# Two transformer layers: gated feed-forward blocks around a three-branch attention mixer

A Trainium2 kernel in raw Bass, and a series of changes to it. Each change is traced through the code, then its result is given.

The kernel streams weight units through three slots of `w_raw`; the scalar engine rounds each to `w_hi`, the vector engine forms the remainder `w_lo`, and the tensor engine multiplies with three products per block. Each layer has two feed-forward parts and a mixer that walks four tiles of heads, with a differential, a forgetting and a stick-breaking attention branch, followed by a gated tail and an output projection. Query, key, probability and output blocks share one buffer `area`, intermediates share `scratch`, and the matmul banks are in `ps`. Every engine runs its own program, and only semaphores order them. `Counts` keeps, per engine, the value that each semaphore must have reached, and `turns` carries these counts through a loop on that engine.

## The inputs

The reference program's inputs, by name, type and shape:

~~~text
x: float32 [1, 512, 1024]
ffn1_norm: float32 [2, 1024]
ffn1_w1: float32 [2, 1024, 2816]
ffn1_w3: float32 [2, 1024, 2816]
ffn1_w2: float32 [2, 2816, 1024]
mix_norm: float32 [2, 1024]
w_in: float32 [2, 1024, 7688]
forget_bias: float32 [2, 8]
diff_lq1: float32 [2, 64]
diff_lk1: float32 [2, 64]
diff_lq2: float32 [2, 64]
diff_lk2: float32 [2, 64]
diff_subln: float32 [2, 128]
proj_a: float32 [2, 512, 1024]
proj_b: float32 [2, 512, 1024]
proj_c: float32 [2, 512, 1024]
w_out: float32 [2, 1024, 1024]
ffn2_norm: float32 [2, 1024]
ffn2_w1: float32 [2, 1024, 2816]
ffn2_w3: float32 [2, 1024, 2816]
ffn2_w2: float32 [2, 2816, 1024]
final_norm: float32 [1024]
~~~

## The kernel

This version passes the check below. Parts that the changes do not touch are left out, as marked.

~~~python
from contextlib import ExitStack, contextmanager
import math
import numpy as np
import concourse.bass as bass
from concourse import mybir
F32 = mybir.dt.float32
F32R = mybir.dt.float32r
BF16 = mybir.dt.bfloat16
F16 = mybir.dt.float16
ACT = mybir.ActivationFunctionType
ALU = mybir.AluOpType
AX_X = mybir.AxisListType.X
P = 128
D_MODEL, SEQ, DEPTH, D_FF = 1024, 512, 2, 2816
HEAD = 64
N_DIFF, N_FOX, N_SB = 4, 8, 8
EPS, SUBLN_EPS = 1e-6, 1e-5
ND = D_MODEL // P
NF = D_FF // P
NQ = SEQ // P
NT = 4
SCALE = 1.0 / math.sqrt(HEAD)
LN_EXP = "natural_log_exp_and_others"
NEG = -1.0e30
UNIT = 8
SLOTS = 3
QK_TILES = 18
FFN_A_UNITS = 2 * NF + 1
W2_UNITS = 3
HEAD_UNITS = 9
TAIL_UNITS = 9
OUT_UNITS = ND + 1
LAYER_UNITS = 2 * (FFN_A_UNITS + W2_UNITS * ND) + HEAD_UNITS * NT + TAIL_UNITS * ND // 2 + OUT_UNITS
N_UNITS = DEPTH * LAYER_UNITS
assert LAYER_UNITS % SLOTS == 0 and FFN_A_UNITS % SLOTS == 0 and OUT_UNITS % SLOTS == 0
Q_OFF = [P * i * (i + 1) // 2 for i in range(NQ)]
K_OFF = [P * (j * NQ - j * (j - 1) // 2) for j in range(NQ)]
TRI = P * NQ * (NQ + 1) // 2
PT_OFF = K_OFF[:-1] + [K_OFF[-1] + P]
PT_SIZE = TRI + P
WIDE = 2 * P
V_AT = (0, 2 * SEQ, 5 * SEQ, 8 * SEQ)
V_COLS = V_AT[-1]
GAINS = 3 * DEPTH + 1
P_GAIN = 0
P_SUBLN = P_GAIN + GAINS * ND
P_FB = P_SUBLN + DEPTH
P_WF = P_FB + DEPTH
P_END = P_WF + DEPTH * ND * N_FOX
C_IDENT, C_ONES, C_SEL = 0, P, 2 * P
C_MASK = C_SEL + N_FOX + N_DIFF
C_EPS = C_MASK + 4
C_END = C_EPS + 2
R_IDENT, R_CAUSAL, R_STRICT, R_NEGTRI, R_NEGONES, ROUNDED = 0, 1, 2, 3, 4, 5
IN_BF16 = R_NEGTRI
TAIL_ORDER = (1, 2, 0)
ALIBI_L, ALIBI_R = 4 * N_FOX, 5 * N_FOX
def lam_init(layer):
    return 0.8 - 0.6 * math.exp(-0.3 * layer)
# ... lines 60 to 71 left out
    def skip(self, sem, n=1):
        self.more[sem] += n
    def next(self, sem, n=1):
        self.more[sem] += n
        return self.value(sem)
    def peek(self, sem, n=1):
        return self.value(sem, n)
# ... lines 79 to 88 left out
    def turns(self, first, last):
        self.fold()
        with self.eng.Fori(first, last) as i:
            self.read()
            yield i
            self.fold()
        self.read()
def trunk(nc, x, stream, params, lambdas, const, const_r, const_b, out):
    ctx = ExitStack()
    with ctx:
        def sb(name, cols, dt=F32):
            return ctx.enter_context(nc.sbuf_tensor(name, [P, cols], dt))
        O_HI, O_LO = 0, 3 * NT * SEQ
        QK = 2 * O_LO
        PT_HI = QK + QK_TILES * SEQ
        PT_LO = PT_HI + PT_SIZE
        AREA = PT_LO + PT_SIZE
        assert AREA >= NF * 2 * SEQ
        M_HI, M_LO = QK, QK + ND * SEQ
# ... lines 108 to 129 left out
        def g_hi(f):
            return area[:, f * 2 * SEQ:f * 2 * SEQ + SEQ]
        def g_lo(f):
            return area[:, f * 2 * SEQ + SEQ:(f + 1) * 2 * SEQ]
        def half(hd):
            return slice(hd * HEAD, (hd + 1) * HEAD)
        def qk_tile(n):
            return area[:, QK + n * SEQ:QK + (n + 1) * SEQ]
        def q_twice(branch, hd):
            return qk_tile(branch % 2 * 8 + hd)
        def k_both(branch, hd):
            return qk_tile(branch % 2 * 8 + 2 + hd)
        def q_rest(branch, hd):
            return qk_tile(16 + hd if branch == 2 else branch * 8 + 4 + hd)
        def k_bias(branch, hd):
            return qk_tile(branch * 8 + 6 + hd)
        run_rounded = q_rest(0, 0)
        def val(branch, part):
            at = V_AT[branch] + part * (V_AT[branch + 1] - V_AT[branch]) // 2
            return v_area[:, at:at + (V_AT[branch + 1] - V_AT[branch]) // 2]
        def val_block(branch, head, part, j):
            at = j * P if branch == 0 else j * 3 * HEAD + head * HEAD
            return val(branch, part)[:, at:at + P]
        def tile(k):
            return scratch[:, k * SEQ:(k + 1) * SEQ]
        def first_square(d):
            return (tile(4), tile(6), bias_l[:], rstd[:])[d % 4]
        prob = [scratch[:, 2 * SEQ:2 * SEQ + TRI], scratch[:, 2 * SEQ + TRI:2 * SEQ + 2 * TRI]]
        acc = tile(7)
        ps = ctx.enter_context(nc.psum_tensor("ps", [P, 8, SEQ], F32))
        AUX, OB, SB0 = 2, 3, 4
        def slot(w, k, b=0):
            return w[:, (k * UNIT + b) * P:(k * UNIT + b + 1) * P]
# ... lines 163 to 165 left out
        def sem(name):
            return ctx.enter_context(nc.semaphore(name))
        x_landed = [sem(f"x_landed{k}") for k in range(2)]
        small_landed = sem("small_landed")
        const_set = sem("const_set")
        landed = [sem(f"landed{k}") for k in range(SLOTS)]
        w_hi_set = sem("w_hi_set")
        w_set = sem("w_set")
        unit_done = sem("unit_done")
        vec_done = sem("vec_done")
        act_done = sem("act_done")
        zeros_set = sem("zeros_set")
        h_set = sem("h_set")
        sq_set = sem("sq_set")
        acc_set = sem("acc_set")
        u_hi_set = sem("u_hi_set")
        u_set = sem("u_set")
        ms_set = sem("ms_set")
        rstd_set = sem("rstd_set")
        gate_in = sem("gate_in")
        gate_out = sem("gate_out")
        up_set = sem("up_set")
        hid_set = sem("hid_set")
        g_hi_set = sem("g_hi_set")
        g_set = sem("g_set")
# ... lines 191 to 230 left out
        def _(sp):
            half = ND * SEQ // 2
            sp.dma_start(par[:], params).then_inc(x_landed[0], 16)
            sp.dma_start(cst[:], const).then_inc(x_landed[0], 16)
            sp.dma_start(h[:, 0:half], x[:, 0:half]).then_inc(x_landed[0], 16)
            counts = Counts(sp, [w_set])
            def load(unit, k):
                sp.dma_start(w_raw[:, k * UNIT * P:(k + 1) * UNIT * P], stream[unit, :, :]).then_inc(landed[k], 16)
            load(0, 0)
            sp.dma_start(h[:, half:], x[:, half:]).then_inc(x_landed[1], 16)
            load(1, 1)
            load(2, 2)
            sp.dma_start(scratch[:, 0:ROUNDED * P], const_r).then_inc(small_landed, 16)
            sp.dma_start(scratch[:, 1024:1024 + 2 * SEQ], const_b).then_inc(small_landed, 16)
            sp.dma_start(scratch[:, 5 * SEQ:6 * SEQ], lambdas).then_inc(small_landed, 16)
            with counts.turns(0, N_UNITS // SLOTS) as i:
                for k in range(SLOTS):
                    sp.wait_ge(w_set, counts.next(w_set))
                    sp.dma_start(w_raw[:, k * UNIT * P:(k + 1) * UNIT * P],
                                 stream[bass.ds(i * SLOTS + SLOTS + k, 1), :, :].rearrange("a p n -> p (a n)")
                                 ).then_inc(landed[k], 16)
            for d in range(ND):
                sp.wait_ge(y_set, d + 1)
                sp.dma_start(out[:, d * SEQ:(d + 1) * SEQ], tile(d)).then_inc(stored, 16)
            sp.wait_ge(stored, 16 * ND)
            for k in range(SLOTS):
                sp.wait_ge(landed[k], 16 * (N_UNITS // SLOTS + 1))
        @block.gpsimd
        def _(pool):
            pool.memset(v_area[:].bitcast(F32), 0.0).then_inc(zeros_set, 1)
        @block.tensor
        def _(pe):
            c = Counts(pe, [w_set, u_set, acc_set, rstd_set, up_set, g_set, h_set, wf_set, staged,
                            rows_set, qk_set, v_set, exp_set, prob_set, pt_set, o_sq, o_rstd, o_set,
                            tail_read, m_set])
            def three(dst, hi, lo, x_hi, x_lo, start, stop, **kw):
                pe.matmul(dst, hi, x_hi, start=start, stop=False, **kw)
                pe.matmul(dst, hi, x_lo, start=False, stop=False, **kw)
                return pe.matmul(dst, lo, x_hi, start=False, stop=stop, **kw)
            def u(k):
                return u_hi[:, k * SEQ:(k + 1) * SEQ], u_lo[:, k * SEQ:(k + 1) * SEQ]
            def u_unit(bank, k, part=(0, UNIT), first=False):
                if part[0] == 0:
                    pe.wait_ge(w_set, c.next(w_set))
                for b in range(*part):
                    if first:
                        pe.wait_ge(u_set, c.next(u_set))
                    last = three(ps[:, bank, :], slot(w_hi, k, b), slot(w_lo, k, b), *u(b),
                                 start=b == 0, stop=b == UNIT - 1)
                return last
# ... lines 281 to 311 left out
            def forget():
                pe.wait_ge(const_set, 2)
                pe.wait_ge(wf_set, c.next(wf_set))
                for k in range(ND):
                    at = PT_HI + k * P
                    last = three(ps[:, AUX, :], area[:, at:at + P], area[:, at + ND * P:at + ND * P + P], *u(k),
                                 start=k == 0, stop=k == ND - 1)
                last.then_inc(forget_mm, 1)
                pe.wait_ge(rstd_set, c.next(rstd_set))
            def scores(branch, hd):
# ... lines 322 to 330 left out
            def turn_probs(buf):
                for i in range(NQ):
                    pe.wait_ge(prob_set, c.next(prob_set))
                    for j in range(i + 1):
                        at = Q_OFF[i] + j * P
                        last = pe.transpose(ps[:, SB0 + j, (i - j) * P:(i - j + 1) * P], prob[buf][:, at:at + P], ident)
                last.then_inc(probs_turned, 1)
            def turn_values(st):
                for j in range(NQ):
                    last = pe.transpose(ps[:, AUX, j * P:(j + 1) * P], tile(st)[:, j * P:(j + 1) * P], ident)
                last.then_inc(turned, 1)
# ... lines 342 to 345 left out
            def weighted(branch, head, first, final):
                if first:
                    pe.wait_ge(v_set, c.next(v_set))
                    pe.wait_ge(o_set, c.next(o_set))
                for j in range(NQ):
                    pe.wait_ge(pt_set, c.next(pt_set))
                    v_hi, v_lo = (val_block(branch, head, p, j) for p in range(2))
                    n, w_hi_j, w_lo_j = wide_keys(j)
                    last = three(ps[:, OB, SEQ - n:SEQ], v_hi, v_lo, w_hi_j, w_lo_j,
                                 start=first and j == 0, stop=final and j == NQ - 1)
                if final:
                    last.then_inc(o_mm, 1)
            def stick_scores(hd):
                k = k_both(2, hd)
                for j in range(NQ):
                    pe.matmul(stick_bank(j)[:, 0:P], ident_b, strict_b, start=True, stop=True)
                for j in range(NQ):
                    m, n = slice(j * P, (j + 1) * P), max(WIDE, (NQ - j) * P)
                    dst = ps[:, SB0 + j, 0:n]
                    pe.matmul(dst, k[:, m], q_twice(2, hd)[:, SEQ - n:], start=False, stop=False,
                              skip_group_check=True)
                    pe.matmul(dst, k[:, m], q_rest(2, hd)[:, SEQ - n:], start=False, stop=True,
                              skip_group_check=True).then_inc(score_set, 1)
# ... lines 369 to 378 left out
                            last.then_inc(stick_set, 1)
            def diff_norm(bank=AUX):
                pe.wait_ge(o_sq, c.next(o_sq))
                pe.matmul(ps[:, bank, :], ones, tile(7), start=True, stop=True).then_inc(o_ms, 1)
            def unit(k, first_block=0, end=UNIT, first=False):
                last = u_unit(k % 2, k % SLOTS, (first_block, end), first)
                if end == UNIT:
                    last.then_inc(unit_done, 1)
            def rest_of_tile(unit):
                pe.wait_ge(staged, c.next(staged, 2))
                unit(0, 0, 3)
                turn_values(0)
                unit(0, 3, 7)
                turn_probs(1)
                unit(0, 7)
                unit(1, 0, 2)
                weighted(1, 1, False, True)
                pe.wait_ge(rows_set, c.next(rows_set, 2))
                pe.wait_ge(qk_set, c.next(qk_set, 2))
                scores(0, 0)
                unit(1, 2, 7)
                pe.wait_ge(exp_set, c.next(exp_set, NQ))
                scores(0, 1)
                c.skip(exp_set, NQ)
                unit(1, 7)
            def heads(before):
                if before:
                    rest_of_tile(unit)
                    pe.wait_ge(staged, c.next(staged))
                    unit(2)
                    turn_probs(0)
                else:
                    unit(0, first=True)
                    sum_of_squares()
                    forget()
                    unit(1)
                    pe.wait_ge(staged, c.next(staged))
                    unit(2)
                pe.wait_ge(staged, c.next(staged))
                unit(3, 0, 3)
                if before:
                    weighted(0, 0, True, True)
                unit(3, 3, 5)
                if before:
                    diff_norm()
                pe.wait_ge(qk_set, c.next(qk_set, 2))
                stick_scores(0)
                unit(3, 5)
                pe.wait_ge(staged, c.next(staged))
                unit(4, 0, 6)
                if before:
                    pe.wait_ge(o_rstd, c.next(o_rstd))
                turn_values(0)
                stick_sums()
                unit(4, 6)
                pe.wait_ge(staged, c.next(staged))
                unit(5, 0, 3)
                weighted(2, 0, True, False)
                stick_scores(1)
                unit(5, 3)
                pe.wait_ge(staged, c.next(staged))
                unit(6, 0, 7)
                stick_sums()
                unit(6, 7)
                pe.wait_ge(staged, c.next(staged))
                unit(7, 0, 4)
                weighted(2, 1, False, True)
                pe.wait_ge(rows_set, c.next(rows_set))
                pe.wait_ge(qk_set, c.next(qk_set, 2))
                scores(1, 0)
                turn_values(1)
                unit(7, 4)
                pe.wait_ge(staged, c.next(staged))
                unit(8, 0, 2)
                turn_probs(0)
                unit(8, 2)
                weighted(1, 0, True, False)
                pe.wait_ge(rows_set, c.next(rows_set))
                scores(1, 1)
                c.skip(exp_set, 2 * NQ)
            def mixer():
                heads(False)
                with c.turns(1, NT) as _t:
                    heads(True)
                def gate(k, first_block=0, end=UNIT):
                    last = u_unit(k, k, (first_block, end))
                    if end == UNIT:
                        last.then_inc(unit_done, 1)
                rest_of_tile(gate)
                pe.wait_ge(v_set, c.peek(v_set))
                gate(2, 0, 5)
                turn_probs(0)
                gate(2, 5, 7)
                weighted(0, 0, True, True)
                gate(2, 7)
                diff_norm(SB0)
                c.skip(o_rstd)
                tail()
            def branch_products(k0, b0, banks, waits):
                for n, branch in enumerate(TAIL_ORDER):
                    if branch == 0:
                        pe.wait_ge(o_set, c.peek(o_set))
                    pe.wait_ge(tail_read, c.peek(tail_read, waits[n]))
                    for k in range(NT):
                        b = b0 + n * NT + k
# ... lines 484 to 492 left out
            def tail():
                def products():
                    branch_products(0, 0, (5, 6, 3), (9, 2, 3))
                    branch_products(1, 4, (7, 4, 5), (7, 12, 12 + 1))
                def gates(before):
                    for k in range(3):
                        pe.wait_ge(tail_read, c.peek(tail_read, before + k))
                        u_unit(k, k).then_inc(unit_done, 1)
                with c.turns(0, ND // 2 - 1) as _i:
# ... lines 502 to 508 left out
                def out_blocks(d, blocks):
                    for b in blocks:
                        if d == 0:
                            pe.wait_ge(m_set, c.next(m_set))
                        last = three(ps[:, 6 + d % 2, :], slot(w_hi, d % SLOTS, b), slot(w_lo, d % SLOTS, b),
                                     area[:, M_HI + b * SEQ:M_HI + (b + 1) * SEQ],
                                     area[:, M_LO + b * SEQ:M_LO + (b + 1) * SEQ], start=b == 0, stop=b == UNIT - 1)
                    return last
                for d in range(2):
                    pe.wait_ge(h_set, c.next(h_set))
                    pe.wait_ge(tail_read, c.peek(tail_read, (2, 7)[d]))
                    pe.wait_ge(w_set, c.next(w_set))
                    out_blocks(d, range(UNIT - 1))
# ... lines 522 to 533 left out
        SQ = tile(5)
        def times(gain):
            return par[:, bass.ds(gain, 1)]
        wf_bank = area[:, PT_HI:PT_HI + 2 * ND * P]
        def neg_max(buf, i):
            return stat[:, 4 * buf + i:4 * buf + i + 1]
# ... lines 540 to 552 left out
        def half_tile(hd):
            return ps[:, AUX, :].rearrange("p (j e) -> p j e", j=NQ)[:, :, hd * HEAD:(hd + 1) * HEAD]
        def half_val(branch, hd, part):
            at = 2 * hd * HEAD
            return val(branch, part).rearrange("p (j e) -> p j e", j=NQ)[:, :, at:at + HEAD]
        @block.scalar
        def _(act):
            c = Counts(act, [*landed, unit_done, act_done, h_set, ms_set, gate_in, hid_set, forget_in,
                             staged, turned, score_set, max_set, probs_turned, sp_set, stick_set, o_mm, o_ms,
                             o_norm, tail_read, m_mid])
            def hi(dst, src):
                return act.activation(dst, src, ACT.Copy)
            def split(k, after=True):
                if after:
                    act.wait_ge(unit_done, c.next(unit_done))
                act.wait_ge(landed[k], c.next(landed[k], 16))
                hi(w_hi[:, k * UNIT * P:(k + 1) * UNIT * P], w_raw[:, k * UNIT * P:(k + 1) * UNIT * P]
                   ).then_inc(w_hi_set, 1)
# ... lines 571 to 584 left out
            def hidden(at, k0, k1):
# ... lines 586 to 589 left out
                act.wait_ge(hid_set, c.next(hid_set))
                hi(area[:, bass.ds(at, SEQ)], tile(3)).then_inc(g_hi_set, 1)
            def ffn(gain):
                norm()
# ... lines 594 to 604 left out
            def forget(layer):
                for k in range(ND):
                    dst = wf_bank[:, k * P:(k + 1) * P].rearrange("p (r n) -> p r n", n=N_FOX)
                    last = hi(dst, wf_source(layer, k))
                last.then_inc(wf_hi_set, 1)
                norm()
                split_qk(2, 0, 0)
                act.wait_ge(forget_in, c.next(forget_in))
                act.activation(tile(2), tile(3), ACT.Abs).then_inc(act_done, 1)
                act.wait_ge(act_done, c.next(act_done))
                act.activation(tile(2), tile(2), ACT.Exp, scale=-1.0).then_inc(act_done, 1)
                act.wait_ge(act_done, c.next(act_done))
                act.activation(tile(2), tile(2), ACT.Ln, bias=1.0).then_inc(forget_out, 1)
                act.wait_ge(forget_in, c.next(forget_in))
                hi(run_rounded, tile(4)).then_inc(forget_out, 1)
            def split_qk(branch, which, k):
                split(k % SLOTS)
                qk_hi(branch, which, k)
            def qk_hi(branch, which, k):
                act.wait_ge(staged, c.next(staged))
                for hd in range(2):
                    src = tile(k % 2)[half(hd), :]
                    if which == 0:
                        hi(q_twice(branch, hd)[half(1 - hd), :], src)
                        last = hi(q_twice(branch, hd)[half(hd), :], src)
                    else:
                        last = hi(k_both(branch, hd)[half(hd), :], src)
                        if branch != 2:
                            last = hi(k_bias(branch, hd)[half(hd), :], src)
                last.then_inc(qk_hi_set, 1)
# ... lines 635 to 639 left out
            def turned_hi():
                act.wait_ge(probs_turned, c.next(probs_turned))
                for j in range(NQ):
                    hi(keys(PT_HI, j), ps[:, SB0 + j, 0:(NQ - j) * P]).then_inc(pt_hi_set, 1)
            def stick_logs():
                for step in range(NQ + 2):
# ... lines 646 to 656 left out
            def softplus_hi():
                for j in range(NQ):
                    act.wait_ge(sp_set, c.next(sp_set))
                    hi(keys(PT_HI, j), key_block(1, j)).then_inc(pt_hi_set, 1)
            def stick_weights():
                for j in range(NQ):
                    act.wait_ge(stick_set, c.next(stick_set))
                    act.activation(key_block(0, j), stick_bank(j), ACT.Exp).then_inc(act_done, 1)
                for j in range(NQ):
                    act.wait_ge(act_done, c.next(act_done))
                    hi(keys(PT_HI, j), key_block(0, j)).then_inc(pt_hi_set, 1)
            def values_hi(branch):
                act.wait_ge(turned, c.next(turned))
                if branch == 0:
                    hi(val(0, 0), ps[:, AUX, :]).then_inc(v_hi_set, 1)
                else:
                    for hd in range(2):
                        hi(half_val(branch, hd, 0), half_tile(hd)).then_inc(v_hi_set, 1)
            def output_hi(branch, t):
                at = (t + branch * NT) * SEQ + O_HI
                if branch == 0:
                    act.wait_ge(o_norm, c.next(o_norm))
                    hi(area[:, bass.ds(at, SEQ)], tile(7)).then_inc(o_hi_set, 1)
                else:
                    act.wait_ge(o_mm, c.next(o_mm))
                    hi(area[:, bass.ds(at, SEQ)], ps[:, OB, :]).then_inc(o_hi_set, 1)
            def output_square():
                act.wait_ge(o_mm, c.next(o_mm))
                act.activation(tile(7), ps[:, OB, :], ACT.Square).then_inc(o_sq, 1)
# ... lines 686 to 691 left out
            def rest_of_tile(t, project):
                values_hi(0)
                turned_hi()
                split(0)
                c.skip(score_set, NQ)
                exps(0)
                output_hi(1, t - 1)
                c.skip(score_set, NQ)
                exps(1)
                split(1)
                if project:
                    qk_hi(2, 0, 0)
                turned_hi()
            def heads(t, before):
                if before:
                    rest_of_tile(t, project=True)
                    qk_hi(2, 2, 1)
                else:
                    split_qk(2, 2, 1)
                c.skip(staged)
                if before:
                    output_square()
                split(2)
                if before:
                    output_rstd()
                stick_logs()
                softplus_hi()
                if before:
                    output_hi(0, t - 1)
                split(0)
                values_hi(2)
                stick_weights()
                split(1)
                qk_hi(1, 0, 3)
                stick_logs()
                softplus_hi()
                qk_hi(1, 2, 4)
                c.skip(staged)
                split(2)
                stick_weights()
                split(0)
                c.skip(score_set, NQ)
                exps(0)
                output_hi(2, t)
                values_hi(1)
                split(1)
                turned_hi()
                qk_hi(0, 0, 6)
                qk_hi(0, 2, 7)
                c.skip(staged)
                split(2)
                c.skip(score_set, NQ)
                exps(1)
            def mixer(layer, gain):
                forget(layer)
                heads(0, False)
                with c.turns(1, NT) as t:
                    heads(t, True)
                rest_of_tile(NT, project=False)
                output_square()
                split(2)
                output_rstd(SB0)
                output_hi(0, NT - 1)
                def gates(splits=True):
                    for k in range(3):
                        if splits:
                            split(k)
                        act.wait_ge(tail_read, c.next(tail_read))
                        act.activation(tile(1 + k), tile(6 * (k % 2)), ACT.Sigmoid).then_inc(gate_out, 1)
                def mixed_hi(at):
                    c.skip(tail_read, 3)
                    act.wait_ge(m_mid, c.next(m_mid))
                    hi(area[:, bass.ds(at, SEQ)], tile(4)).then_inc(m_hi_set, 1)
                def pair(at):
                    split(0)
                    mixed_hi(at + M_HI)
                    split(1)
                    split(2)
                    gates()
                    mixed_hi(at + (M_HI + SEQ))
                act.preload_act_table(ACT.Sigmoid)
                gates(splits=False)
                with c.turns(0, ND // 2 - 1) as i:
                    pair(i * (2 * SEQ))
                    gates()
                pair((ND - 2) * SEQ)
                for d in range(ND):
                    split(d % SLOTS)
                    follow(d * SEQ, gain + d)
                split(2)
# ... lines 782 to 795 left out
            hi(cst_b[:], scratch[:, 0:IN_BF16 * P])
            hi(cst_r[:], scratch[:, IN_BF16 * P:ROUNDED * P]).then_inc(const_set, 1)
            act.wait_ge(lam_in, 1)
            act.activation(lam[:, 4:8], lam[:, 8:12], ACT.Exp).then_inc(lam_out, 1)
# ... lines 800 to 806 left out
        def _(dve):
# ... lines 808 to 813 left out
            def split(k):
                dve.wait_ge(w_hi_set, c.next(w_hi_set))
                at = slice(k * UNIT * P, (k + 1) * UNIT * P)
                lo(w_lo[:, at], w_raw[:, at], w_hi[:, at]).then_inc(w_set, 1)
# ... lines 818 to 822 left out
            def add_square(square):
                dve.wait_ge(sq_set, c.next(sq_set))
                dve.tensor_tensor(acc, acc, square, ALU.add).then_inc(acc_set, 1)
                dve.wait_ge(acc_set, c.next(acc_set))
            def update(at, bank, factor, gain):
                dve.scalar_tensor_tensor(h[:, bass.ds(at, SEQ)], ps[:, bank, :], factor,
                                         h[:, bass.ds(at, SEQ)], ALU.mult, ALU.add).then_inc(h_set, 1)
                dve.wait_ge(h_set, c.next(h_set))
                u_part(at, gain)
                add_square(SQ)
            def hidden(at, pair, k0, k1):
                a, b, e, v = tile(0), tile(1), tile(2), tile(3)
                dve.wait_ge(unit_done, c.next(unit_done))
                dve.tensor_tensor(a, ps[:, 2 * pair, :], rstd[:], ALU.mult).then_inc(gate_in, 1)
                c.skip(gate_in)
                split(k0)
                dve.wait_ge(unit_done, c.next(unit_done))
                dve.tensor_tensor(b, ps[:, 2 * pair + 1, :], rstd[:], ALU.mult).then_inc(up_set, 1)
                dve.wait_ge(up_set, c.next(up_set))
                dve.wait_ge(gate_out, c.next(gate_out))
                dve.tensor_tensor(v, e, b, ALU.mult).then_inc(hid_set, 1)
                split(k1)
                dve.wait_ge(g_hi_set, c.next(g_hi_set))
                lo(area[:, bass.ds(at + SEQ, SEQ)], v, area[:, bass.ds(at, SEQ)]).then_inc(g_set, 1)
            def ffn(gain):
                dve.wait_ge(rstd_set, c.next(rstd_set))
# ... lines 849 to 863 left out
                        split(2)
            def forget(layer):
                dve.wait_ge(wf_hi_set, c.next(wf_hi_set))
                for k in range(ND):
                    dst, hi_part = (wf_bank[:, (n + k) * P:(n + k + 1) * P].rearrange("p (r n) -> p r n", n=N_FOX)
                                    for n in (ND, 0))
                    last = lo(dst, wf_source(layer, k), hi_part)
                last.then_inc(wf_set, 1)
                dve.wait_ge(rstd_set, c.next(rstd_set))
                stage_qk(2, 0, 0)
                y, soft, neg, run = tile(3), tile(2), tile(6), tile(4)
                dve.wait_ge(forget_mm, c.next(forget_mm))
                for part in (PT_HI, PT_LO):
                    zeros = area[:, part + PT_OFF[-1] - P:part + PT_OFF[-1]]
                    dve.memset(zeros.bitcast(F32), 0.0)
                for hd in range(2):
                    dve.memset(q_rest(2, hd)[half(1 - hd), :].bitcast(F32), 0.0)
                dve.tensor_tensor(y, ps[:, AUX, :], rstd[:], ALU.mult).then_inc(vec_done, 1)
                dve.wait_ge(vec_done, c.next(vec_done))
                dve.tensor_scalar(y, y, par[:, bass.ds(layer + P_FB, 1)], None, ALU.add).then_inc(forget_in, 1)
                dve.wait_ge(forget_in, c.next(forget_in))
                dve.tensor_scalar(neg, y, -1.0, 0.0, ALU.mult, ALU.max).then_inc(vec_done, 1)
                dve.wait_ge(vec_done, c.next(vec_done))
                dve.wait_ge(forget_out, c.next(forget_out))
                dve.tensor_tensor_scan(run, soft, neg, 0.0, ALU.add, ALU.add).then_inc(forget_in, 1)
                dve.wait_ge(forget_in, c.next(forget_in))
                dve.wait_ge(forget_out, c.next(forget_out))
                run_hi = run_rounded.bitcast(F32)
                lo(soft, run, run_rounded).then_inc(vec_done, 1)
                dve.wait_ge(vec_done, c.next(vec_done))
                def mask(k):
                    return cst[:, C_MASK + k:C_MASK + k + 1]
                dve.scalar_tensor_tensor(bias_l[:], run_hi, mask(0), base_l[:], ALU.mult, ALU.add).then_inc(vec_done, 1)
                dve.wait_ge(vec_done, c.next(vec_done))
                dve.scalar_tensor_tensor(bias_l[:], soft, mask(1), bias_l[:], ALU.mult, ALU.add).then_inc(vec_done, 1)
                dve.wait_ge(vec_done, c.next(vec_done))
                stage(1, 1.0)
                dve.scalar_tensor_tensor(neg, run_hi, mask(2), base_r[:], ALU.mult, ALU.add).then_inc(vec_done, 1)
                dve.wait_ge(vec_done, c.next(vec_done))
                for branch in (1, 0):
                    for hd in range(2):
                        o = half(1 - hd)
                        last = dve.scalar_tensor_tensor(k_bias(branch, hd)[o, :], soft[o, :], mask(3)[o, :],
                                                        neg[o, :], ALU.mult, ALU.add)
                last.then_inc(vec_done, 1)
                dve.wait_ge(vec_done, c.next(vec_done))
            def stage(k, scale):
                take(k, scale)
                split(k % SLOTS)
            def take(k, scale):
                if k >= 2:
                    dve.wait_ge(qk_set, c.peek(qk_set, 0))
                dve.wait_ge(unit_done, c.next(unit_done))
                dve.scalar_tensor_tensor(tile(k % 2), ps[:, k % 2, :], scale, rstd[:], ALU.mult, ALU.mult
                                         ).then_inc(staged, 1)
            def stage_qk(branch, which, k):
                stage(k, SCALE if which == 0 else 1.0)
                qk_lo(branch, which, k)
# ... lines 922 to 931 left out
            def rows(head, branch, hd):
                o = half(1 - hd)
                dve.tensor_scalar(q_rest(branch, hd)[o, :], bias_l[o, :], cst[o, bass.ds(head + C_SEL, 1)], None,
                                  ALU.mult).then_inc(rows_set, 1)
            def block_max(buf, i):
                dve.wait_ge(score_set, c.next(score_set))
                top = stat[:, 24 + i:25 + i]
                dve.reduce_max(top, ps[:, SB0 + i, 0:(i + 1) * P], AX_X).then_inc(vec_done, 1)
                dve.wait_ge(vec_done, c.next(vec_done))
                dve.tensor_scalar(neg_max(buf, i), top, -1.0, None, ALU.mult).then_inc(max_set, 1)
            def softmax(buf, done):
                for i in range(NQ + 1):
                    if i < NQ:
                        block_max(buf, i)
                    if i > 0:
# ... lines 947 to 949 left out
                        q = query_block(buf, i - 1)
                        dve.tensor_scalar(q, q, inverse(buf, i - 1), None, ALU.mult).then_inc(done, 1)
                        c.skip(done)
            def difference(layer):
                dve.wait_ge(vec_done, c.peek(vec_done, 0))
                for i in range(NQ + 1):
                    if i < NQ:
                        block_max(1, i)
                    if i > 0:
# ... lines 959 to 961 left out
                        dve.tensor_scalar(inverse(1, i - 1), inverse(1, i - 1), lam[:, bass.ds(layer, 1)],
                                          None, ALU.mult).then_inc(vec_done, 1)
                        dve.wait_ge(vec_done, c.next(vec_done))
                        dve.scalar_tensor_tensor(query_block(0, i - 1), query_block(1, i - 1), inverse(1, i - 1),
                                                 query_block(0, i - 1), ALU.mult, ALU.add).then_inc(prob_set, 1)
            def turned_lo():
                for j in range(NQ):
                    dve.wait_ge(pt_hi_set, c.next(pt_hi_set))
                    lo(keys(PT_LO, j), ps[:, SB0 + j, 0:(NQ - j) * P], keys(PT_HI, j)).then_inc(pt_set, 1)
            def stick_softplus():
                c.skip(score_set, NQ)
                for j in range(NQ):
                    dve.wait_ge(log_set, c.next(log_set))
                    k = key_block(1, j)
                    dve.scalar_tensor_tensor(k, stick_bank(j), 0.0, k, ALU.max, ALU.add).then_inc(sp_set, 1)
                for j in range(NQ):
                    dve.wait_ge(pt_hi_set, c.next(pt_hi_set))
# ... lines 979 to 1003 left out
            def used(k):
                dve.wait_ge(unit_done, c.next(unit_done))
                split(k)
            def rest_of_tile(t, layer, project):
                values_lo(0)
                turned_lo()
                if project:
                    stage(0, SCALE)
                else:
                    used(0)
                softmax(0, vec_done)
                output_lo(1, t - 1, layer)
                difference(layer)
                if project:
                    stage(1, 1.0)
                else:
                    used(1)
                turned_lo()
            def heads(t, layer, before):
                if before:
                    rest_of_tile(t, layer, project=True)
                    qk_lo(2, 0, 0)
                    qk_lo(2, 2, 1)
                else:
                    qk_lo(2, 2, 1)
                stage(2, 1.0)
                stick_softplus()
                if before:
                    output_lo(0, t - 1, layer)
                stage(3, SCALE)
                values_lo(2)
                stick_lo()
                stage(4, 1.0)
                qk_lo(1, 0, 3)
                stick_softplus()
                qk_lo(1, 2, 4)
                stage(5, 1.0)
                rows(t * 2, 1, 0)
                stick_lo()
                stage(6, SCALE)
                softmax(0, prob_set)
                output_lo(2, t, layer)
                values_lo(1)
                rows(t * 2 + 1, 1, 1)
                stage(7, 1.0)
                turned_lo()
                qk_lo(0, 0, 6)
                take(8, 1.0)
                qk_lo(0, 2, 7)
                split(2)
                softmax(1, prob_set)
                for hd in range(2):
                    rows(t + N_FOX, 0, hd)
            def gates(splits=True):
                for k in range(3):
                    if splits:
                        dve.wait_ge(unit_done, c.next(unit_done))
                    elif k == 2:
                        dve.wait_ge(gate_out, c.peek(gate_out))
                    dve.tensor_tensor(tile(6 * (k % 2)), ps[:, k, :], rstd[:], ALU.mult).then_inc(tail_read, 1)
                    c.skip(tail_read)
                    if splits:
                        split(k)
                dve.wait_ge(gate_out, c.next(gate_out, 3))
            def mix(banks, at, inside):
                m, part = tile(4), tile(5)
                for b in range(3):
# ... lines 1071 to 1074 left out
                    dve.tensor_tensor(part if b else m, tile(1 + b), ps[:, banks[b], :], ALU.mult
                                      ).then_inc(tail_read, 1)
                    dve.wait_ge(tail_read, c.next(tail_read))
                    if b:
                        done = m_mid if b == 2 else vec_done
                        dve.tensor_tensor(m, m, part, ALU.add).then_inc(done, 1)
                        dve.wait_ge(done, c.next(done))
                    if b == 1 and inside == (0, 2):
                        split(0)
                dve.wait_ge(m_hi_set, c.next(m_hi_set))
                lo(area[:, bass.ds(at + M_LO, SEQ)], m, area[:, bass.ds(at + M_HI, SEQ)]).then_inc(m_set, 1)
            def mixer(layer, gain):
                forget(layer)
                heads(0, layer, False)
                with c.turns(1, NT) as t:
                    heads(t, layer, True)
                rest_of_tile(NT, layer, project=False)
                used(2)
                output_lo(0, NT - 1, layer)
                def pair(at):
                    mix((5, 6, 3), at, (0, 2))
                    used(1)
                    used(2)
                    gates()
                    mix((7, 4, 5), at + SEQ, (1,))
                gates(splits=False)
                with c.turns(0, ND // 2 - 1) as i:
                    pair(i * (2 * SEQ))
                    gates()
                pair((ND - 2) * SEQ)
                dve.memset(acc, 0.0).then_inc(vec_done, 1)
                dve.wait_ge(vec_done, c.next(vec_done))
                for d in range(ND):
                    dve.wait_ge(unit_done, c.next(unit_done))
                    update(d * SEQ, 6 + d % 2, 1.0, gain + d)
                    split(d % SLOTS)
                dve.wait_ge(unit_done, c.next(unit_done))
                split(2)
# ... lines 1113 to 1132 left out
            pairs = tile(4)[:, 0:n * HEAD]
            dve.tensor_tensor(pairs, SQ[:, 0:n * HEAD], SQ[:, n * HEAD:2 * n * HEAD], ALU.mult).then_inc(vec_done, 1)
            dve.wait_ge(vec_done, c.next(vec_done))
            dve.reduce_sum(lam[:, 8:8 + n], pairs.rearrange("p (a b) -> p a b", b=HEAD), AX_X).then_inc(lam_in, 1)
            dve.wait_ge(lam_out, 1)
            for layer in range(DEPTH):
# ... lines 1139 to 1141 left out
                dve.tensor_scalar(lam[:, layer:layer + 1], lam[:, layer:layer + 1], -lam_init(layer), None,
                                  ALU.add).then_inc(vec_done, 1)
                dve.wait_ge(vec_done, c.next(vec_done))
                dve.tensor_scalar(lam[:, 2 + layer:3 + layer], par[:, P_SUBLN + layer:P_SUBLN + layer + 1],
                                  1.0 - lam_init(layer), None, ALU.mult).then_inc(vec_done, 1)
                dve.wait_ge(vec_done, c.next(vec_done))
            dve.tensor_copy(base_l[:], scratch[:, 1024:1024 + SEQ])
# ... lines 1149 to 1173 left out
    def block(n):
        return r[:, n * P:(n + 1) * P]
# ... lines 1176 to 1192 left out
    def columns(w, at, n=1):
        return w[:, at:at + n * P].reshape(ND, P, n, P).transpose(2, 1, 0, 3)
# ... lines 1195 to 1218 left out
def small_params(a):
    p = np.zeros((P, P_END), np.float32)
    gains = []
    for n in range(DEPTH):
        gains += [a["ffn1_norm"][n], a["mix_norm"][n], a["ffn2_norm"][n]]
        p[:, P_SUBLN + n] = a["diff_subln"][n]
        p[:, P_FB + n] = np.tile(a["forget_bias"][n], P // N_FOX)
# ... lines 1226 to 1230 left out
def lambda_rows(a):
    rows = [a[f"diff_l{x}{m}"][n] for x in "qk" for n in range(DEPTH) for m in (1, 2)]
    return np.tile(np.concatenate(rows)[None, :], (P, 1))
def kernel(**inputs):
# ... lines 1235 to 1246 left out
    aps = [nc.dram_tensor(name, v.shape, F32, kind="ExternalInput").ap() for name, v in arrays.items()]
    out = nc.dram_tensor("out", (P, ND * SEQ), F32, kind="ExternalOutput").ap()
# ... lines 1249 to 1252 left out
~~~

## The check

Each version is built for the chip and then run in the instruction-level simulator with its race detector on. The run must end, and the outputs must be finite and agree with the reference within bounds. A version can fail by a data race (a PSUM bank conflict among them), a semaphore race, a deadlock, NaN or inf, wrong values, a read of memory that it has not written, or a refusal by the build. The simulator fills memory that was never written with NaN and refuses most reads of bytes that still belong to an earlier tile.

## Change 1, to the kernel above

~~~diff
--- before.py
+++ after.py
@@ -458,7 +458,7 @@
                 c.skip(exp_set, 2 * NQ)
             def mixer():
                 heads(False)
-                with c.turns(1, NT) as _t:
+                for _t in range(1, NT):
                     heads(True)
                 def gate(k, first_block=0, end=UNIT):
                     last = u_unit(k, k, (first_block, end))
@@ -617,6 +617,11 @@
                 act.activation(tile(2), tile(2), ACT.Ln, bias=1.0).then_inc(forget_out, 1)
                 act.wait_ge(forget_in, c.next(forget_in))
                 hi(run_rounded, tile(4)).then_inc(forget_out, 1)
+            def key_bias():
+                act.wait_ge(forget_in, c.next(forget_in))
+                for branch in (1, 0):
+                    for hd in range(2):
+                        hi(k_bias(branch, hd)[half(1 - hd), :], tile(6)[half(1 - hd), :])
             def split_qk(branch, which, k):
                 split(k % SLOTS)
                 qk_hi(branch, which, k)
@@ -708,6 +713,7 @@
                     qk_hi(2, 2, 1)
                 else:
                     split_qk(2, 2, 1)
+                    key_bias()
                 c.skip(staged)
                 if before:
                     output_square()
@@ -900,13 +906,8 @@
                 stage(1, 1.0)
                 dve.scalar_tensor_tensor(neg, run_hi, mask(2), base_r[:], ALU.mult, ALU.add).then_inc(vec_done, 1)
                 dve.wait_ge(vec_done, c.next(vec_done))
-                for branch in (1, 0):
-                    for hd in range(2):
-                        o = half(1 - hd)
-                        last = dve.scalar_tensor_tensor(k_bias(branch, hd)[o, :], soft[o, :], mask(3)[o, :],
-                                                        neg[o, :], ALU.mult, ALU.add)
-                last.then_inc(vec_done, 1)
-                dve.wait_ge(vec_done, c.next(vec_done))
+                dve.scalar_tensor_tensor(neg, soft, mask(3), neg, ALU.mult, ALU.add).then_inc(forget_in, 1)
+                c.skip(forget_in)
             def stage(k, scale):
                 take(k, scale)
                 split(k % SLOTS)
@@ -1086,7 +1087,7 @@
             def mixer(layer, gain):
                 forget(layer)
                 heads(0, layer, False)
-                with c.turns(1, NT) as t:
+                for t in range(1, NT):
                     heads(t, layer, True)
                 rest_of_tile(NT, layer, project=False)
                 used(2)
~~~

The change has the vector engine finish the key bias in `neg`, moves the copies into `k_bias` to a scalar-engine `key_bias`, and unrolls the tile loops of the tensor and vector engines. Two things are to be checked: whether `tile(6)` is complete when `key_bias` reads it and `k_bias` complete when `scores` does, and whether semaphore counts still agree with the scalar engine's `turns` loop.

`neg` is `tile(6)`. Its last `scalar_tensor_tensor` follows waits on `vec_done` for `soft` and for the first `neg`, and raises `forget_in`, the third per layer. The scalar engine takes three: before `ACT.Abs`, before `hi(run_rounded, tile(4))` and in `key_bias`; `c.skip(forget_in)` keeps the vector engine's count. The copies fill `half(1 - hd)`, while `qk_hi` fills `half(hd)`. The scalar engine's `split(2)` follows the copies, and the Trainium skill's page "PSUM — Partial Sum Buffer" gives ScalarE a strict FIFO queue. `stage(2, 1.0)` waits for that `w_hi_set` and raises the `w_set` that `unit(5, 0, 3)` takes; `scores(1, 0)` comes after `unit(7, 0, 4)`. `stick_softplus` also comes after `stage(2, 1.0)`, so it reuses `scratch` only after the copies have read `tile(6)`.

`turns(1, NT)` makes three trips and so does `range(1, NT)`. Per trip the tensor engine raises nine `unit_done` and the other two engines count them, and nine `staged` are raised and counted. `turns` opens `self.eng.Fori` on one engine alone. `rows(t * 2, 1, 0)` takes an integer, which `heads(0, layer, False)` passes already.

Verdict: it passes the check.

Result: the version passed the check.

## Change 2, to the kernel above

~~~diff
--- before.py
+++ after.py
@@ -873,11 +873,6 @@
                 stage_qk(2, 0, 0)
                 y, soft, neg, run = tile(3), tile(2), tile(6), tile(4)
                 dve.wait_ge(forget_mm, c.next(forget_mm))
-                for part in (PT_HI, PT_LO):
-                    zeros = area[:, part + PT_OFF[-1] - P:part + PT_OFF[-1]]
-                    dve.memset(zeros.bitcast(F32), 0.0)
-                for hd in range(2):
-                    dve.memset(q_rest(2, hd)[half(1 - hd), :].bitcast(F32), 0.0)
                 dve.tensor_tensor(y, ps[:, AUX, :], rstd[:], ALU.mult).then_inc(vec_done, 1)
                 dve.wait_ge(vec_done, c.next(vec_done))
                 dve.tensor_scalar(y, y, par[:, bass.ds(layer + P_FB, 1)], None, ALU.add).then_inc(forget_in, 1)
~~~

The change removes the vector engine's memsets of the pad columns in `PT_HI` and `PT_LO` and of the opposite halves of `q_rest(2, hd)`. Two things are to be checked: whether those halves of `q_rest(2, hd)` hold zeros when `stick_scores` multiplies by them, and whether the `P` columns before `PT_OFF[-1]` hold zeros when `weighted` reads the last block through `wide_keys`.

`q_rest(2, 0)` and `q_rest(2, 1)` are `qk_tile(16)` and `qk_tile(17)`, columns 20480 to 21503 of `area`. The feed-forward products take `NF * 2 * SEQ` = 22528 columns, so `g_hi(20)` and `g_lo(20)` lie on exactly these tiles. Without the memset their opposite halves keep such old products, not zeros, and `stick_scores` adds them times the keys. These values are wrong but written, and would show only when outputs are compared.

`PT_HI` is 21504, `PT_LO` is 22912 and `PT_OFF` is 0, 512, 896, 1280. Block 2 is 256 columns and ends at offset 1152, so the pad is offsets 1152 to 1279. In `PT_HI` it lies inside `wf_bank`, which ends at column 23552, and holds old forget weights. In `PT_LO` it is columns 24064 to 24191, past both `wf_bank` and the feed-forward products, and between two key blocks.

No write reaches those columns. The last block has 128 columns but `WIDE` is 256, so `stick_sums`, which comes before `weighted`, takes the pad in; its product with the `PT_LO` part reads unwritten memory in the first tile of layer 0.

Verdict: it reads memory that it has not written, or goes out of bounds.

Result: the version read memory that it had not written, or went out of bounds.

~~~text
RuntimeError: Attempt to read data for sbuf tensor area (id: 13) accessed memory that's partially uninitialized
~~~

## Change 3, on top of change 1

~~~diff
--- before.py
+++ after.py
@@ -175,6 +175,7 @@
         vec_done = sem("vec_done")
         act_done = sem("act_done")
         zeros_set = sem("zeros_set")
+        pads_set = sem("pads_set")
         h_set = sem("h_set")
         sq_set = sem("sq_set")
         acc_set = sem("acc_set")
@@ -258,11 +259,19 @@
         @block.gpsimd
         def _(pool):
             pool.memset(v_area[:].bitcast(F32), 0.0).then_inc(zeros_set, 1)
+            for layer in range(DEPTH):
+                pool.wait_ge(forget_mm, layer + 1)
+                for hd in range(2):
+                    pool.memset(q_rest(2, hd)[half(1 - hd), :].bitcast(F32), 0.0)
+                for part in (PT_HI, PT_LO):
+                    zeros = area[:, part + PT_OFF[-1] - P:part + PT_OFF[-1]]
+                    last = pool.memset(zeros.bitcast(F32), 0.0)
+                last.then_inc(pads_set, 1)
         @block.tensor
         def _(pe):
             c = Counts(pe, [w_set, u_set, acc_set, rstd_set, up_set, g_set, h_set, wf_set, staged,
                             rows_set, qk_set, v_set, exp_set, prob_set, pt_set, o_sq, o_rstd, o_set,
-                            tail_read, m_set])
+                            tail_read, m_set, pads_set])
             def three(dst, hi, lo, x_hi, x_lo, start, stop, **kw):
                 pe.matmul(dst, hi, x_hi, start=start, stop=False, **kw)
                 pe.matmul(dst, hi, x_lo, start=False, stop=False, **kw)
@@ -388,9 +397,8 @@
                 pe.wait_ge(staged, c.next(staged, 2))
                 unit(0, 0, 3)
                 turn_values(0)
-                unit(0, 3, 7)
+                unit(0, 3)
                 turn_probs(1)
-                unit(0, 7)
                 unit(1, 0, 2)
                 weighted(1, 1, False, True)
                 pe.wait_ge(rows_set, c.next(rows_set, 2))
@@ -422,6 +430,8 @@
                 if before:
                     diff_norm()
                 pe.wait_ge(qk_set, c.next(qk_set, 2))
+                if not before:
+                    pe.wait_ge(pads_set, c.next(pads_set))
                 stick_scores(0)
                 unit(3, 5)
                 pe.wait_ge(staged, c.next(staged))
@@ -751,7 +761,7 @@
             def mixer(layer, gain):
                 forget(layer)
                 heads(0, False)
-                with c.turns(1, NT) as t:
+                for t in range(1, NT):
                     heads(t, True)
                 rest_of_tile(NT, project=False)
                 output_square()
@@ -879,11 +889,6 @@
                 stage_qk(2, 0, 0)
                 y, soft, neg, run = tile(3), tile(2), tile(6), tile(4)
                 dve.wait_ge(forget_mm, c.next(forget_mm))
-                for part in (PT_HI, PT_LO):
-                    zeros = area[:, part + PT_OFF[-1] - P:part + PT_OFF[-1]]
-                    dve.memset(zeros.bitcast(F32), 0.0)
-                for hd in range(2):
-                    dve.memset(q_rest(2, hd)[half(1 - hd), :].bitcast(F32), 0.0)
                 dve.tensor_tensor(y, ps[:, AUX, :], rstd[:], ALU.mult).then_inc(vec_done, 1)
                 dve.wait_ge(vec_done, c.next(vec_done))
                 dve.tensor_scalar(y, y, par[:, bass.ds(layer + P_FB, 1)], None, ALU.add).then_inc(forget_in, 1)
~~~

The change moves the pad memsets to GPSIMD under a new `pads_set`, runs `turn_probs(1)` after all of `unit(0, 3)`, and unrolls the scalar engine's tile loop. Two things are to be checked: whether `pads_set`, raised by the last memset alone, covers all four before the tensor engine reads them, and whether the wait on `forget_mm` orders the memsets after every earlier use of those bytes.

The four memsets stand in one order on one queue, and `last.then_inc(pads_set, 1)` sits on the `PT_LO` pad. An instruction completes when all eight Q7 cores have done their share, and each core takes its shares in order, so this one increment covers all four before `stick_scores(0)`.

`forget_mm` is raised by the final matmul of `forget`, which is the last to read `wf_bank`, and with it the `PT_HI` pad. Matmuls complete in program order, so the previous readers of the other bytes on the tensor engine are past too.

What decides is the order among the memsets. Core k serves partitions 16k to 16k + 15 of every instruction, counted from its first partition: `q_rest(2, 0)[half(1), :]` starts at 64, so core 0 writes partitions 64 to 79, while in the full-height `PT_HI` pad memset core 4 does. The Trainium skill's "GPSIMD Engine Reference" says that consecutive Pool instructions are no barrier between cores. Cores 4 to 7 have no share in either half-height memset, so core 4 can start the pad while core 0 still writes. No wait separates two cores writing the same partitions.

Verdict: it fails with a data race.

Result: the version failed with a data race.

~~~text
RaceCondition: Serialization hazard (Pool instruction with Q7 core 0 writing SBUF partitions 64-79 then Pool instruction with Q7 core 4 writing SBUF partitions 64-79): the earlier instruction is Pool instruction #6 and engine Pool is only synchronized with Pool instructions through #5 when the current instruction issues; two Q7 cores both reading, or both writing, the same 16 SBUF partitions at the same time can corrupt data and hang the Pool engine (seen on trn2 hardware). Make the Pool engine wait for the earlier instruction's completion before it issues the current one.
Earlier instruction:
I-131 :  PL Memset wait:S[forget_mm]>=1 out=[dt.float32@area_set+1576960:[[24320, 64], [1, 512]]] mode=Const constant=0 
Current instruction:
I-133 :  PL Memset out=[dt.float32@area_set+22656:[[24320, 128], [1, 128]]] mode=Const constant=0 
~~~

## Change 4, on top of change 1

~~~diff
--- before.py
+++ after.py
@@ -458,7 +458,7 @@
                 c.skip(exp_set, 2 * NQ)
             def mixer():
                 heads(False)
-                for _t in range(1, NT):
+                with c.turns(1, NT) as _t:
                     heads(True)
                 def gate(k, first_block=0, end=UNIT):
                     last = u_unit(k, k, (first_block, end))
@@ -617,11 +617,6 @@
                 act.activation(tile(2), tile(2), ACT.Ln, bias=1.0).then_inc(forget_out, 1)
                 act.wait_ge(forget_in, c.next(forget_in))
                 hi(run_rounded, tile(4)).then_inc(forget_out, 1)
-            def key_bias():
-                act.wait_ge(forget_in, c.next(forget_in))
-                for branch in (1, 0):
-                    for hd in range(2):
-                        hi(k_bias(branch, hd)[half(1 - hd), :], tile(6)[half(1 - hd), :])
             def split_qk(branch, which, k):
                 split(k % SLOTS)
                 qk_hi(branch, which, k)
@@ -713,7 +708,6 @@
                     qk_hi(2, 2, 1)
                 else:
                     split_qk(2, 2, 1)
-                    key_bias()
                 c.skip(staged)
                 if before:
                     output_square()
~~~

The change restores the tensor engine's tile loop and removes `key_bias` and its call, leaving the vector engine's code as it was. Two things are to be checked: whether `k_bias(branch, hd)[half(1 - hd), :]` is written in each layer before `scores` reads it, and whether the scalar engine's count of `forget_in` matches the vector engine's increments in every layer.

In the version it starts from, the vector engine leaves the key bias in `neg`, and `key_bias` alone carries it into `k_bias(branch, hd)[half(1 - hd), :]`; of that tile `qk_hi` writes only `half(hd)`. With `key_bias` gone, the bias never gets there, and `scores` multiplies by whatever `area` held. Those values are wrong, but outputs are compared only after the run ends.

The vector engine still raises `forget_in` three times per layer: on the `P_FB` add, on the scan and on the last `neg`, which it counts with `c.skip(forget_in)`. The scalar engine now takes two. In layer 0 values 1 and 2 fit. In layer 1 the wait before `ACT.Abs` asks for 3, which layer 0 has already given, whereas the new `y` is announced by 4.

So once `split_qk(2, 0, 0)` is past, `ACT.Abs` reads `tile(3)` at once. The vector engine writes `y`, the same `tile(3)`, from `ps[:, AUX, :]` after `forget_mm`, and before that write it waits for nothing that `ACT.Abs` or a later activation raises. Read and write of `scratch` are unordered during the run.

Verdict: it fails with a data race.

Result: the version failed with a data race.

~~~text
RaceCondition: Single-core race (core 0)
WRITE(scratch) without proper synchronization with prior op READ(scratch) which is Activation instruction #1010, but this WRITE is only synchronized with Activation instructions through #1009.
Prior Instruction I-4479 : ACT Activation wait:S[forget_in]>=R[Activation_tmp_4476] out=[dt.float32@scratch_set+1024:[[4096, 128], [1, 512]]] in=[dt.float32@scratch_set+1536:[[4096, 128], [1, 512]], 0, 1, 0] func=ActivationFunctionType.Abs  update:S[act_done]++1
Current Instruction I-7232 : DVE TensorTensor out=[dt.float32@scratch_set+1536:[[4096, 128], [1, 512]]] in=[dt.float32@ps_set+1024:[[4096, 128], [1, 512]], dt.float32@rstd_set:[[512, 128], [1, 512]]] op=AluOpType.mult  update:S[vec_done]++1
~~~

## Change 5, on top of change 1

~~~diff
--- before.py
+++ after.py
@@ -175,6 +175,7 @@
         vec_done = sem("vec_done")
         act_done = sem("act_done")
         zeros_set = sem("zeros_set")
+        pads_set = sem("pads_set")
         h_set = sem("h_set")
         sq_set = sem("sq_set")
         acc_set = sem("acc_set")
@@ -258,11 +259,20 @@
         @block.gpsimd
         def _(pool):
             pool.memset(v_area[:].bitcast(F32), 0.0).then_inc(zeros_set, 1)
+            for layer in range(DEPTH):
+                pool.wait_ge(forget_mm, layer + 1)
+                pool.memset(q_rest(2, 0)[half(1), :].bitcast(F32), 0.0).then_inc(pads_set, 1)
+                pool.wait_ge(pads_set, 4 * layer + 1)
+                pool.memset(q_rest(2, 1)[half(0), :].bitcast(F32), 0.0).then_inc(pads_set, 1)
+                for n, part in enumerate((PT_HI, PT_LO)):
+                    pool.wait_ge(pads_set, 4 * layer + 2 + n)
+                    zeros = area[:, part + PT_OFF[-1] - P:part + PT_OFF[-1]]
+                    pool.memset(zeros.bitcast(F32), 0.0).then_inc(pads_set, 1)
         @block.tensor
         def _(pe):
             c = Counts(pe, [w_set, u_set, acc_set, rstd_set, up_set, g_set, h_set, wf_set, staged,
                             rows_set, qk_set, v_set, exp_set, prob_set, pt_set, o_sq, o_rstd, o_set,
-                            tail_read, m_set])
+                            tail_read, m_set, pads_set])
             def three(dst, hi, lo, x_hi, x_lo, start, stop, **kw):
                 pe.matmul(dst, hi, x_hi, start=start, stop=False, **kw)
                 pe.matmul(dst, hi, x_lo, start=False, stop=False, **kw)
@@ -388,9 +398,8 @@
                 pe.wait_ge(staged, c.next(staged, 2))
                 unit(0, 0, 3)
                 turn_values(0)
-                unit(0, 3, 7)
+                unit(0, 3)
                 turn_probs(1)
-                unit(0, 7)
                 unit(1, 0, 2)
                 weighted(1, 1, False, True)
                 pe.wait_ge(rows_set, c.next(rows_set, 2))
@@ -422,6 +431,8 @@
                 if before:
                     diff_norm()
                 pe.wait_ge(qk_set, c.next(qk_set, 2))
+                if not before:
+                    pe.wait_ge(pads_set, c.next(pads_set, 4))
                 stick_scores(0)
                 unit(3, 5)
                 pe.wait_ge(staged, c.next(staged))
@@ -879,11 +890,6 @@
                 stage_qk(2, 0, 0)
                 y, soft, neg, run = tile(3), tile(2), tile(6), tile(4)
                 dve.wait_ge(forget_mm, c.next(forget_mm))
-                for part in (PT_HI, PT_LO):
-                    zeros = area[:, part + PT_OFF[-1] - P:part + PT_OFF[-1]]
-                    dve.memset(zeros.bitcast(F32), 0.0)
-                for hd in range(2):
-                    dve.memset(q_rest(2, hd)[half(1 - hd), :].bitcast(F32), 0.0)
                 dve.tensor_tensor(y, ps[:, AUX, :], rstd[:], ALU.mult).then_inc(vec_done, 1)
                 dve.wait_ge(vec_done, c.next(vec_done))
                 dve.tensor_scalar(y, y, par[:, bass.ds(layer + P_FB, 1)], None, ALU.add).then_inc(forget_in, 1)
~~~

The change moves the pad memsets to GPSIMD, each raising `pads_set` and waiting for the one before, and runs `turn_probs(1)` after all of `unit(0, 3)`. Two things are to be checked: whether the tensor engine's wait on `pads_set` covers all four memsets of its layer before their bytes are read, and whether raising `unit_done` before `turn_probs(1)` keeps the engines' waits satisfiable and ordered.

Per layer `pads_set` rises by four. The second memset waits for `4 * layer + 1`, the pads for `4 * layer + 2` and `4 * layer + 3`, so no two of one layer are in flight together; the next layer's first waits for a `forget_mm` that the tensor engine raises after it has taken these four. The Trainium skill's "GPSIMD Engine Reference" makes completion the point where all eight cores are done. The tensor engine takes `c.next(pads_set, 4)` once per layer, 4 and then 8, before `stick_scores(0)`, the first reader of `q_rest(2, 0)`; `weighted` comes later. `forget_mm` at `layer + 1` puts the memsets behind the matmuls that read `wf_bank` and all earlier ones, and beyond it GPSIMD waits only for its own `pads_set`, so no circle forms.

`unit(0, 3)` runs blocks 3 to 7, and its last matmul raises `unit_done` after all reads of slot 0. In `rest_of_tile` the scalar engine calls `turned_hi()` before `split(0)`, and the vector engine `turned_lo()` before `stage(0, SCALE)` or `used(0)`. Both thus wait on the turned probabilities first, and an early count simply stands. Unit 0 fills bank 0, while `turn_probs` fills banks 4 to 7, and its `prob_set` increments come from an earlier `softmax`, which needs nothing of unit 0.

Verdict: it passes the check.

Result: the version passed the check.
